# A change to a kernel

A Trainium2 kernel in raw Bass. Each change is traced through the code before it is run; then its result is given, and at the end why.

## The inputs

From the reference program:

~~~python
D_MODEL = 1024
BATCH = 1
SEQ = 256
DEPTH = 2
HEAD_DIM = 64
N_HEADS = D_MODEL // HEAD_DIM
MOBA_HEADS = N_HEADS // 2
DIL_HEADS = N_HEADS - MOBA_HEADS
MOBA_BLOCK = 256
MOBA_TOPK = 3
MOBA_QCHUNK = 16
DIL_PAIRS = ((128, 1), (512, 4), (2048, 16))
DIL_BLOCK = 128
NSA_HEADS = N_HEADS
NSA_GROUPS = 4
NSA_HPG = NSA_HEADS // NSA_GROUPS
NSA_CMP_LEN = 32
NSA_CMP_STRIDE = 16
NSA_CMP_HIDDEN = 2 * HEAD_DIM
NSA_SEL_BLOCK = 64
NSA_SEL_TOPN = 16
NSA_WINDOW = 512
NSA_WIN_BLOCK = 128
NSA_QCHUNK = 32
NSA_FORCE = 1.0e6
REL_BUCKETS = 32
REL_MAX_DIST = 2048
FFN_HIDDEN = -((-8 * D_MODEL) // (3 * 256)) * 256
PLE_DIM = 256
N_EVEN = (DEPTH + 1) // 2
N_ODD = DEPTH // 2
RMS_EPS = 1e-6
ATTN_SCALE = HEAD_DIM ** -0.5
F32 = jnp.float32
N_HEADS_2 = 8
N_KV_HEADS = 2
ATTN_WIDTH = N_HEADS_2 * HEAD_DIM
KV_WIDTH = N_KV_HEADS * HEAD_DIM
WINDOW = 128
BLOCK = 128
ROPE_DIM = HEAD_DIM // 4
ROPE_THETA = 500000.0
CONV_WIDTH = D_MODEL - ATTN_WIDTH
CONV_K = 3
N_EXPERT_GROUPS = 4
def setup_inputs(seed=0):
    out = dict(first_inputs(seed))
    for name, value in second_inputs(seed + 1).items():
        if name != "x":
            out[name + "_2"] = value
    return out
def setup_inputs(seed=0):
    import zlib
    import numpy as np
    out = dict(_drawn_inputs(seed))
    spreads = {}
    factors = {'norm_mix': 5.418,
     'norm_ffn': 2.821,
     'norm_ple': 8.0,
     'qn_moba': 8.0,
     'kn_moba': 8.0,
     'qn_dil': 8.0,
     'kn_dil': 8.0,
     'qn_nsa': 8.0,
     'kn_cmp': 8.0,
     'kn_slc': 8.0,
     'kn_win': 8.0,
     'cmp_k_pos': 7.999,
     'cmp_k_b1': 8.0,
     'cmp_k_b2': 8.0,
     'cmp_v_b1': 8.0,
     'cmp_v_b2': 5.48,
     'attn_sink_2': 8.0,
     'norm_attn_out_2': 4.325,
     'norm_conv_out_2': 4.967,
     'norm_ffn_2': 3.546,
     'b_router_group_2': 5.258,
     'b_router_expert_2': 4.737,
     'norm_final_2': 2.731}
    for name, (base, spread) in spreads.items():
        noise = np.random.default_rng([zlib.crc32(name.encode()), seed]).standard_normal(out[name].shape)
        drawn = base * np.exp(spread * noise) if base else spread * noise
        out[name] = jnp.asarray(drawn.astype(out[name].dtype))
    for name, factor in factors.items():
        out[name] = (out[name] * factor).astype(out[name].dtype)
    return out
~~~

## The kernel

This version passes the check below. Parts that the changes do not touch are left out, as marked.

~~~python
from contextlib import ExitStack
import concourse.bass as bass
from concourse import mybir
import numpy as np
F32 = mybir.dt.float32
F32R = mybir.dt.float32r
I32 = mybir.dt.int32
ALU = mybir.AluOpType
ACT = mybir.ActivationFunctionType
AX = mybir.AxisListType.X
P = 128
S = 256
NT = S // P
D = 1024
KC = D // P
HD = 64
# ... lines 17 to 25 left out
NE, NEG = 32, 4
DE = 512
W = 64
NS = 2 * S
NSP = NS + W
# ... lines 31 to 33 left out
JOBS = NE + NS // W
EPS = 1e-6
OFF = -1.0e30
# ... lines 37 to 39 left out
G_NORM = [0, 16, 32, 8, 24, 40, 48, 64, 56, 72]
G_ATT, G_CONV, G_CW, G_B1, PRM_ROWS = 80, 88, 96, 120, 122
H_POS, HEAD_ROWS = 8, 40
C_ID, C_TRI, C_I512, C_I32, C_I4, C_VALID, C_COS, C_SIN, C_SEL, C_W = 0, 128, 256, 768, 800, 804, 805, 821, 837, 897
def view(ap, off, dims):
    return bass.AP(tensor=ap.tensor, offset=ap.offset + off, ap=[list(ap.ap[0])] + [list(d) for d in dims])
def build(nc, A, out):
    ctx = ExitStack()
    with ctx:
# ... lines 49 to 56 left out
        xs = sb("xs", [P, NT, D])
        NBAND = 8
        with nc.sbuf_tensor("first_band", [P, NB], F32):
            with nc.sbuf_tensor("xsp", [P, 2, NT * D], F32R) as xsp:
# ... lines 61 to 63 left out
        with nc.sbuf_tensor("token_slots", [P, KC * NSP], F32):
            with nc.sbuf_tensor("selT", [P, 4, S], F32R) as selT:
                pass
        qkv = sb("qkv", [P, 6144])
        with nc.sbuf_tensor("windows", [P, 2, 8, 16 * 2 * NG], F32R) as windows:
            pass
        with nc.sbuf_tensor("pairs", [P, 16, S], F32R) as pairs:
# ... lines 71 to 76 left out
        xw = sb("xw", [P, KC, W])
        wr = sb("wr", [P, 2, KC, NEG + NE])
        cst = sb("cst", [P, C_W])
        ones = sb("ones", [P, P])
# ... lines 81 to 89 left out
        rms = sb("rms", [P, 256])
# ... lines 91 to 98 left out
        tab = sb("tab", [1, 2 * JOBS + 1], I32)
        pb = [ctx.enter_context(nc.psum_tensor(f"pb{i}", [P, 512], F32)) for i in range(8)]
# ... lines 101 to 148 left out
        qkf = qk[:, :, :].rearrange("p a b -> p (a b)")
        xsT = qkv[:, 0:KC * NSP].rearrange("p (k s) -> p k s", k=KC)
        gslot = rms[:, 152:156]
        def y_slots(half):
            return parts[:, (SPL0[2] + 1 + half) % SPL, :, :]
# ... lines 154 to 156 left out
        diag = [xs[:, 1, 2 * P + P * t:2 * P + P * (t + 1)] for t in range(NT)]
        rrow, rrow2 = (xw[:].rearrange("p k s -> p (k s)")[:, S * i:S * (i + 1)] for i in range(2))
        gsc = xs[:, 0, 0:512].rearrange("p (a b) -> p a b", a=2)
        gsel = qkf[:, 2560:3584].rearrange("p (t s) -> p t s", t=NT)
        rt = qkf[:, 0:2048]
# ... lines 162 to 172 stand in the diff
        rel_loaded = sem("rel_loaded")
        arrived = [[sem(f"arrived{g}_{i}") for i in range(RAW)] for g in (0, 1, 3)]
        arrived = [arrived[0], arrived[1], arrived[0], arrived[2]]
        hi_done = {g: sem(f"hi_done{g}") for g in (0, 2)}
        lo_done = {g: sem(f"lo_done{g}") for g in (0, 2)}
        used = [sem(f"used{g}") for g in range(4)]
        par2_loaded, p_loaded, p_ready = sem("par2_loaded"), sem("p_loaded"), sem("p_ready")
# ... lines 180 to 183 left out
        dch, ach, pch = sem("dve_chain"), sem("act_chain"), sem("pool_chain")
        sq_done, rstd_done = sem("sq_done"), sem("rstd_done")
# ... lines 186 to 189 left out
        op_ready, h_done = sem("op_ready"), sem("h_done")
# ... lines 191 to 209 left out
        pos_ready, tab_done, sel_done = sem("pos_ready"), sem("tab_done"), sem("sel_done")
        ga_ready, xsT_a, xsT_v = sem("ga_ready"), sem("xsT_a"), sem("xsT_v")
        gct_ready, gct_done = sem("gct_ready"), sem("gct_done")
        cx_done, yt_v, op_ready2 = sem("cx_done"), sem("yt_v"), sem("op_ready2")
        xw_ready, ys_done, gs_done, us_done, gt_ready, yt2_ready = ([sem(f"{n}{i}") for i in range(2)] for n in (
# ... lines 215 to 218 left out
        job_ready, job_cols = sem("job_ready"), sem("job_cols")
        yt_ready, yt_done = sem("yt_ready"), sem("yt_done")
        out_ready, stored = sem("out_ready"), sem("stored")
# ... lines 222 to 236 left out
        PJ = []
# ... lines 238 to 244 left out
        OPW, FFW, PLW, CMPW, CVW = {}, {}, {}, {}, {}
# ... lines 246 to 250 left out
        def add_ffn(f):
            gate, up, down = [], [], []
# ... lines 253 to 287 left out
        def gate_up(j):
            q0 = 2 if isinstance(j, int) and j == 0 else 0
            return [(q0 + 2 * m + hf, m, hf) for m in range(2) for hf in range(2)]
        def down_at(last):
            return 0 if last else 4
# ... lines 293 to 297 left out
        NEXT = {0: (0, PJ[0][0][0]), 1: (0, FFW[0][0][0]), 2: (0, PLW[0][0]), 3: (0, PJ[PJ_AT[1]][0][0]), 4: (0, FFW[1][0][0]),
# ... lines 299 to 383 left out
                {7: [(0, 0)], 9: [(0, 1), (1, 0)], 10: [(1, 1)], 11: [(2, 0)], 13: [(2, 1), (3, 0)], 16: [(3, 1)],
                 18: [(4, 0), (4, 1)]}]
        ST = [step_list(l) for l in range(4)]
# ... lines 387 to 392 stand in the diff
        ROOTS, ROOT_AT = [], {}
        def root(key, wait, col, n, width, parts=P):
            ROOT_AT[key] = len(ROOTS) + 1
            ROOTS.append((wait, col, n, parts, width))
        root(("norm", 0), (sq_done, 2), R_NORM[0], 2, D)
        for part in range(2):
            root(("head", 0, part), (hss, 2 * part + 2), R_HEAD[0] + 32 * part, 32, HD)
        for n in range(1, 4):
            root(("norm", n), (sq_done, 2 * n + 2), R_NORM[n], 2, D)
        for part in range(2):
            root(("head", 1, part), (hss, 4 + 2 * part + 2), R_HEAD[1] + 32 * part, 32 - 16 * part, HD)
        root("cmp", (ss_done, 1), R_CMP, 4, HD, NCMP)
        for n in range(4, 7):
            root(("norm", n), (sq_done, 2 * n + 2), R_NORM[n], 2, D)
        root(("mixed", 0), (yss_done, 1), R_ATT[0], 4, CW)
# ... lines 408 to 415 stand in the diff
        def par(dst, src):
            PARS.append((dst, src))
        for r0, name in ((0, "norm_mix"), (16, "norm_ffn"), (32, "norm_ple"), (48, "norm_mix_2"), (64, "norm_ffn_2")):
# ... lines 419 to 424 left out
        NPAR0 = len(PARS)
        for half in range(2):
            cols = slice(HD * half, HD * (half + 1))
# ... lines 428 to 442 left out
        def _(sp):
            sp.dma_start(h[:], A["x"][0].rearrange("(t p) d -> p t d", p=P)).then_inc(x_loaded, 16)
            def load(seg, i):
                dst, src, place, _, _ = stream[seg][i]
                if i >= RAW:
                    sp.wait_ge(lo_done[seg], i - RAW + 1)
                elif seg:
                    sp.wait_ge(used[1], at(more, 6, i - RAW + 1))
                sp.dma_start(dst, src).then_inc(arrived[seg][place], 16)
            ws = [[A[n][l] for n in ("w_expert_gate_2", "w_expert_up_2", "w_expert_down_2")] for l in range(2)]
            def load_job(l, j, e, q, m, hf):
                if isinstance(j, int) and 6 * j - 2 + q < RAW:
                    sp.wait_ge(lo_done[2 * l], len(stream[2 * l]) - RAW + 6 * j - 2 + q + 1)
                else:
                    sp.wait_ge(used[2 * l + 1], at(j, 6, q - 7))
# ... lines 458 to 461 left out
                sp.dma_start(raw[:, place, :].rearrange("p (k n) -> p k n", k=k), src).then_inc(arrived[2 * l + 1][place], 16)
            def expert(j):
                return sp.value_load(tab[0:1, bass.ds(j, 1)], min_val=0, max_val=NE - 1)
            for l in range(2):
# ... lines 466 to 470 left out
                sp.wait_ge(tab_done, l + 1)
                more = sp.value_load(tab[0:1, 2 * JOBS:2 * JOBS + 1], min_val=NS // W - 2, max_val=JOBS - 2)
                def step(j):
                    e, e1 = expert(at(j, 1, 0)), expert(at(j, 1, -1))
                    for q, m, hf in gate_up(j):
                        load_job(l, j, e, q, m, hf)
                    for hf in range(2):
                        load_job(l, j, e1, down_at(False) + hf, 2, hf)
                step(1)
                with sp.Fori(0, more) as j:
                    step(j)
                e1 = expert(at(more, 1, -1))
# ... lines 483 to 490 stand in the diff
                for q in range(q0, q1):
                    if q >= 2:
# ... lines 493 to 498 left out
            nc.gpsimd.memset(mhalf[:], -0.5).then_inc(pch, 1)
            for dst, src in PARS[NPAR0:]:
                nc.gpsimd.dma_start(dst, src).then_inc(par2_loaded, 16)
            for r, (wait, col, n, parts_n, width) in enumerate(ROOTS):
# ... lines 503 to 528 left out
                if r == ROOT_AT[("norm", 10)] - 1:
                    pool.wait_ge(yt_ready, 9)
                    nc.gpsimd.dma_start(gfin, A["norm_final_2"].rearrange("(a d) -> a d", a=1).broadcast_to([P, D]))\
                        .then_inc(par2_loaded, 16)
                for l in range(2):
                    if r == ROOT_AT[("mixed", l)] - 1:
                        pool.wait_ge(half_sq, 6 * (l + 1))
                        for n_add, width_add in ((1, 512), (2, 256)):
                            for x in (asq, gcT):
# ... lines 538 to 550 stand in the diff
            act.dma_start(cst[:], A["consts"]).then_inc(cst_loaded, 16)
            for dst, src in PARS[:NPAR0]:
                act.dma_start(dst, src).then_inc(par_loaded, 16)
# ... lines 554 to 557 left out
            def split_to(seg, n):
                while split[seg] < min(n, len(stream[seg])):
# ... lines 560 to 562 left out
                    if k >= SPL:
                        act.wait_ge(used[seg], k - SPL + 1)
                    elif seg and k:
                        act.wait_ge(op_ready2, 2 * k)
                    nc.scalar.activation(parts[:, (SPL0[seg] + k) % SPL, 0, 0:kk * nn], raw[:, place, 0:kk * nn],
                                         ACT.Copy).then_inc(hi_done[seg], 1)
                    split[seg] += 1
            def squares(n):
                if n:
                    act.wait_ge(h_done, 4 * n)
                else:
                    act.wait_ge(x_loaded, 16)
                for t in range(NT):
                    nc.scalar.activation(xs[:, t, :], h[:, t, :], ACT.Square,
                                         accum_out=rms[:, R_NORM[n] + t:R_NORM[n] + t + 1]).then_inc(sq_done, 1)
            def evac_half(n, half):
# ... lines 579 to 581 left out
                for c in range(4 * half, 4 * half + 4):
                    act.wait_ge(tp_ready, tp_turned(m) + c // 2 + 1)
                    src = turn_bank(n, c)[:, S * (c % 2):S * (c % 2 + 1)]
                    col = G_NORM[n]
                    nc.scalar.activation(xT[:, 0, c, :], src, ACT.Copy, scale=gT[:, col + c:col + c + 1]).then_inc(xT_a, 1)
            def turned(n):
                seg, first = NEXT[n] if n in NEXT else (0, 0)
# ... lines 589 to 597 left out
            def rows(n, b):
                act.wait_ge(row_ready, ROWS_AT[n] + 1)
                nc.scalar.activation(rrow, b[:, 0:S], ACT.Copy).then_inc(row_done, 1)
                if n >= 6:
                    nc.scalar.activation(rrow2, b[:, 0:S], ACT.Square).then_inc(row_done, 1)
            def evac_proj(layer, hi):
                seg = SEG[layer]
                for g in range(PJ_AT[layer], hi):
# ... lines 606 to 609 left out
                    if n == 48:
                        act.wait_ge(used[seg], halves[1] + 1)
                        nc.scalar.activation(gate_t, pb[2][0:n, 0:S], ACT.Copy).then_inc(win_a, 1)
                    act.wait_ge(pj_ready, g + 1)
                    act.wait_ge(rstd_done, ROOT_AT[("norm", N_PROJ[layer])])
                    d = qkv_t(0)[:, dst:dst + n] if layer < 2 else qkv2[:, 0, dst:dst + n]
                    x = pb[2][:, S:S + n] if n == 48 else pb[(2 * g) % 4][:, 0:n]
                    nc.scalar.activation(d, x, ACT.Copy, scale=rstd(N_PROJ[layer], 0)).then_inc(pj_a, 1)
# ... lines 618 to 621 left out
            def head_squares(layer, part, groups):
                act.wait_ge(pj_a, groups)
                act.wait_ge(pj_v, groups)
                for t in range(NT):
# ... lines 626 to 632 left out
                    nc.scalar.activation(dst, src, ACT.Square).then_inc(hsq, 1)
            def compress_in():
                for b in range(4):
                    act.wait_ge(cT_ready, 1)
                    kv, g = b // 2, 2 * (b % 2)
                    for odd, rows in enumerate((slice(0, HD), slice(HD, P))):
                        nc.scalar.activation(win_part(rows, kv, 0, g), win_rows(pb[4 + b], odd), ACT.Copy).then_inc(cT_rounded, 1)
# ... lines 640 to 652 left out
            def pair_hi(layer, i):
# ... lines 654 to 658 left out
                else:
                    l = layer - 2
                    nc.scalar.activation(asq[:, S * c:S * (c + 1)], src, ACT.Square).then_inc(half_sq, 1)
                    nc.scalar.activation(oT[0][:, c, :], src, ACT.Copy,
                                         scale=gT[:, G_ATT + 4 * l + c:G_ATT + 4 * l + c + 1]).then_inc(xT_a, 1)
# ... lines 664 to 672 left out
            def exps(layer, i):
# ... lines 674 to 684 left out
                for jb in range(2):
                    for t in range(NT):
                        col = 4 * g + 2 * jb + t
                        act.wait_ge(s_max, col + 1)
                        p = probs(g, jb, u.wide)[:, u.c0[t]:u.c0[t] + u.nk[t]]
                        nc.scalar.activation(p, p, ACT.Exp, scale=-1.0, bias=nmax[:, col:col + 1],
                                             accum_out=den[:, col:col + 1]).then_inc(e_done, 1)
# ... lines 692 to 710 left out
            def ffn(f):
                gate, up, down = FFW[f]
                for q in range(NQ):
                    split_to(0, up[q] + 1)
                    act.wait_ge(gsc_done, NQ * f + q + 1)
                    nc.scalar.activation(th, gsc, ACT.Tanh, scale=0.5).then_inc(th_done, 1)
# ... lines 717 to 720 left out
            def transpose_p(f):
                act.wait_ge(p_ready, f + 1)
                act.wait_ge(used[0], FFW[f][2][-1] + 1)
# ... lines 724 to 730 left out
            def ple(f):
# ... lines 732 to 734 left out
                for c in range(2):
                    for t in range(NT):
                        if t:
                            act.wait_ge(used[0], PLW[f][1][c][1] + 1)
# ... lines 739 to 741 left out
                        nc.scalar.activation(xs[:, t, 512 * c:512 * (c + 1)], pb[2 * c + t][:], ACT.Tanh,
                                             scale=rms[:, r:r + 1]).then_inc(ple_th, 1)
# ... lines 744 to 750 left out
            def mixer(l):
# ... lines 752 to 756 left out
                def squares_out(half):
                    act.wait_ge(y_done, 2 * l + half + 1)
# ... lines 759 to 780 left out
            def moe(l):
# ... lines 782 to 784 left out
                nc.scalar.activation(wrs[:, :, 0, :], wr[:, l, :, :], ACT.Copy).then_inc(wr_rounded, 1)
                turned(n)
                act.wait_ge(rstd_done, ROOT_AT[("norm", n)])
                for t in range(NT):
                    nc.scalar.activation(xsp[:, 0, D * t:D * (t + 1)], h[:, t, :], ACT.Copy, scale=rstd(n, t))\
# ... lines 790 to 794 left out
                for k in range(0, KC, 2):
                    act.wait_ge(ga_ready, KC * l + k + 1)
                    if k == 4:
# ... lines 798 to 810 stand in the diff
                    act.wait_ge(used[seg], at(j, 6, q - 1))
                    nc.scalar.activation(dst, pb[bank][:], ACT.Copy).then_inc(done[l], 1)
                def first_parts(j, back, m, dst):
                    act.wait_ge(gt_ready[l], at(j, 2, m + 1 - 2 * back))
                    nc.scalar.activation(dst.rearrange("p (k s) -> p k s", k=4),
                                         pb[2 + m][:].rearrange("p (k i s) -> p k i s", k=4, i=2)[:, :, 0, :],
                                         ACT.Copy).then_inc(eg_first[l], 1)
                def tanh(j, back):
                    act.wait_ge(g_added[l], at(j, 1, 1 - back))
                    nc.scalar.activation(ea, eg, ACT.Tanh, scale=0.5).then_inc(eth_done[l], 1)
                def results(j, back):
                    act.wait_ge(used[seg], at(j, 6, -2 if back == 2 else 0))
                    for c in range(2):
                        nc.scalar.activation(ys[:, 512 * c:512 * (c + 1)], pb[4 + c][:], ACT.Copy).then_inc(ys_done[l], 1)
                def to_slots(j, back):
                    s0 = act.value_load(tab[0:1, bass.ds(at(j, 1, JOBS - back), 1)], min_val=0, max_val=NS)
                    for b in range(2):
                        act.wait_ge(yt2_ready[l], at(j, 2, b + 1 - 2 * back))
                        nc.scalar.activation(ysT[:, 4 * b:4 * b + 4, bass.ds(s0, W)],
                                             pb[6 + b][:].rearrange("p (k i s) -> p k i s", k=4, i=2)[:, :, 0, :],
                                             ACT.Copy).then_inc(y_first[l], 1)
# ... lines 832 to 838 stand in the diff
                        first_parts(j, 1, 0, eg)
                        first_parts(j, 1, 1, eu)
                        tanh(j, 1)
                    if later:
                        to_slots(j, 2)
                    products(j, gs, gs_done, 0, g1)
                    products(j, us, us_done, 1, u1)
                step(0)
                step(1)
# ... lines 848 to 858 left out
                for i in range(8):
                    act.wait_ge(yt_ready, 8 * l + i + 1)
                    nc.scalar.activation(y_slots(i // 4)[:, 0, 512 * (i % 4):512 * (i % 4 + 1)], pb[4 + i % 4][:], ACT.Copy,
                                         scale=gslot[:, i % 4:i % 4 + 1]).then_inc(yt_done, 1)
# ... lines 863 to 869 left out
            for f in range(2):
# ... lines 871 to 877 left out
                if f == 0:
# ... lines 879 to 882 left out
                    for t in range(NT):
                        nc.scalar.activation(gates[:, t, :], qkv_t(t)[:, 2560:2608], ACT.Tanh, scale=0.5).then_inc(g_th, 1)
                    for kv in range(2):
                        act.wait_ge(used[0], CMPW[kv] + 1)
                        nc.scalar.activation(hidw[0:NWIN, kv, :], pb[kv][0:NWIN, 0:2 * P], ACT.Copy).then_inc(win_a, 1)
                        nc.scalar.activation(hidp[:, kv, :], pb[2 + kv][0:2, 0:2 * P], ACT.Copy).then_inc(win_a, 1)
                    act.wait_ge(gel_in, 1)
                    nc.scalar.activation(cmph[:, :, 2, 0:60], cmph[:, :, 1, 0:60], ACT.Tanh, scale=GELU).then_inc(gel_th, 1)
# ... lines 891 to 893 left out
            for l in range(2):
                mixer(l)
                out_splits(2 + l)
# ... lines 897 to 903 stand in the diff
            def setup():
                pe.wait_ge(par_loaded, 16 * NPAR0)
                nc.tensor.transpose(pb[0][:, 0:PRM_ROWS], prm[0:PRM_ROWS, 0, :], ident[0:PRM_ROWS, 0:PRM_ROWS])\
                    .then_inc(set_ready, 1)
            def setup_rest():
                pe.wait_ge(rel_loaded, 48)
                mm(pb[6][0:NH, :], relb[:], oneh, start=True, stop=True).then_inc(set_ready, 1)
                pe.wait_ge(par2_loaded, 16 * (len(PARS) - NPAR0))
# ... lines 912 to 918 left out
            def turn_half(n, half):
                if n:
                    pe.wait_ge(h_done, 4 * n + 2 * half - 2)
                else:
                    pe.wait_ge(x_loaded, 16)
                for c in range(4 * half, 4 * half + 4):
                    b = turn_bank(n, c)
                    for t in range(NT):
                        i = nc.tensor.transpose(b[:, S * (c % 2) + P * t:S * (c % 2) + P * (t + 1)],
                                                h[:, t, P * c:P * (c + 1)], ident)
                    if c % 2:
                        i.then_inc(tp_ready, 1)
# ... lines 931 to 939 left out
            def project(layer, m):
# ... lines 941 to 943 left out
                for g in range(PJ_AT[layer], PJ_AT[layer] + (6 if layer < 2 else 2)):
                    halves, n, _ = PJ[g]
                    if n == 48:
                        pe.wait_ge(pj_a, g - 1)
                        for hf, s in enumerate(halves):
# ... lines 949 to 952 left out
                            ins.then_inc(used[seg], 1)
                        continue
                    for hf, s in enumerate(halves):
# ... lines 956 to 959 left out
                        for t in range(NT):
# ... lines 961 to 967 left out
                            if t:
                                ins.then_inc(used[seg], 1)
# ... lines 970 to 1163 left out
            def ffn(f, m):
                gate, up, down = FFW[f]
# ... lines 1166 to 1220 left out
            def p_proj(f):
# ... lines 1222 to 1231 left out
                ins.then_inc(used[0], 1)
            def ple(f, m):
                wait_xT(m)
                for c in range(2):
                    for hf, s in enumerate(PLW[f][1][c]):
                        pe.wait_ge(lo_done[0], s + 1)
                        for t in range(NT):
# ... lines 1239 to 1241 left out
                            if t:
                                ins.then_inc(used[0], 1)
# ... lines 1244 to 1247 left out
            def compress():
# ... lines 1249 to 1251 left out
                for kv in range(2):
# ... lines 1253 to 1268 left out
                    ins.then_inc(used[0], 1)
# ... lines 1270 to 1290 left out
            def conv(l, i, halves=(0, 1)):
# ... lines 1292 to 1299 left out
                for q in halves:
                    for k in range(KC):
                        ins = three(pb[6 + i % 2][:, S * q:S * (q + 1)], xT, both(seg, s), k, k, slice(0, S),
                                    slice(P * q, P * (q + 1)), k == 0, k == KC - 1, flip=True)
                if 1 in halves:
                    ins.then_inc(used[seg], 1)
            def token_sums(l):
                pe.wait_ge(quad_done, 4 * (l + 1))
                for j, x in ((0, asq), (2, gcT)):
# ... lines 1309 to 1314 stand in the diff
                for k0, t in ((0, 0), (0, 1), (4, 0), (4, 1)):
# ... lines 1316 to 1321 stand in the diff
                            ins = mm(pb[t][:, 0:2 * (NEG + NE)], xT[:, i, k, P * t:P * (t + 1)],
# ... lines 1323 to 1328 stand in the diff
                    ins = mm(pb[1][0:NE, 0:P], a[t], ones[:], start=(t == 0), stop=(t == 1))
                ins.then_inc(cnt_ready, 1)
                pos = pb[2][:, 0:2 * NE]
                mm(pos, tri, asg0[:, NE:3 * NE], start=True, stop=False)
                mm(pos, ones[:], asg0[:, 0:2 * NE], start=False, stop=False)
                cm, wm = rt[0:NE, 512:640], rt[0:NE, 640:641]
                pe.wait_ge(cnt_done, 2 * l + 1)
# ... lines 1336 to 1349 stand in the diff
                            if group == 0:
                                if i == 0:
                                    pe.wait_ge(sel_done, 4 * l + t + 1)
# ... lines 1353 to 1355 left out
                            for k in range(4 * group, 4 * group + 4):
                                ins = mm(gather_bank(k)[:], view(xsp[:, i, :], D * t + 512 * (k // 4) + k % 4, [[4, P]]), sel[:, t, :],
# ... lines 1358 to 1360 left out
                def gates_turned():
# ... lines 1362 to 1369 left out
                    for c in range(4):
                        for t in range(NT):
                            ins = mm(pb[7][:, c:c + 1], gsel[:, t, P * c:P * (c + 1)], ones[:, 0:1], start=(t == 0), stop=(t == 1))
                    ins.then_inc(gct_ready, 1)
                seg = 2 * l + 1
# ... lines 1375 to 1388 stand in the diff
                        ins = nc.tensor.transpose(pb[2 + m][:, P * q:P * (q + 1)],
                                                  view(src, 256 * (q // 2) + q % 2, [[2, P]]), ident)
                    ins.then_inc(gt_ready[l], 1)
# ... lines 1392 to 1399 left out
                def down(j, back, q0):
                    pe.wait_ge(eh_done[l], at(j, 1, 1 - back))
                    for hf in range(2):
                        landed(j, q0 + hf)
                        w = job_weights(l, q0 + hf, SHAPES[2])
                        for c in range(2):
                            for k in range(2):
                                ins = mm(pb[4 + c][W * k:W * (k + 1), :], ehj[:, 2 * hf + k, :],
                                         w[:, k, 512 * c:512 * (c + 1)], start=(hf == 0), stop=(hf == 1))
                        ins.then_inc(used[seg], 1)
                def step(j):
# ... lines 1411 to 1429 stand in the diff
                with pe.Fori(0, more) as j:
                    step(j)
                turn(more, 1, 0, gs, gs_done)
                turn(more, 1, 1, us, us_done)
                results(more, 2)
                down(more, 1, down_at(True))
                results(more, 1)
                pe.wait_ge(yadd_done[l], at(more, 2, 1))
                def slots_turned(half, c):
                    for kk in range(4):
                        ins = nc.tensor.transpose(pb[4 + c][:, P * kk:P * (kk + 1)], ysT[:, 4 * half + kk, P * c:P * (c + 1)], ident)
# ... lines 1441 to 1460 stand in the diff
            turn_half(0, 1)
            project(0, 0)
            pe.wait_ge(set_done, 3)
# ... lines 1464 to 1485 left out
        def _(dve):
            v = nc.vector
            chain = [0]
            def link(ins):
                chain[0] += 1
                ins.then_inc(dch, 1)
                dve.wait_ge(dch, chain[0])
            def root_wait(key):
                dve.wait_ge(rstd_done, ROOT_AT[key])
# ... lines 1495 to 1516 left out
            def evac_half(n, half):
                m = M_NORM[n]
                for c in range(4 * half, 4 * half + 4):
# ... lines 1520 to 1522 left out
                    col = G_NORM[n]
                    v.scalar_tensor_tensor(xT[:, 1, c, :], src, gT[:, col + c:col + c + 1], hi, ALU.mult, ALU.subtract)\
                        .then_inc(xT_v, 1)
            def rows(n):
                root_wait(("norm", n))
                for t in range(NT):
                    v.tensor_scalar(diag[t], ident, rstd(n, t), None, ALU.mult).then_inc(diag_done, 1)
            def evac_proj(layer, hi):
                seg = SEG[layer]
                for g in range(PJ_AT[layer], hi):
# ... lines 1533 to 1545 left out
                    else:
                        dve.wait_ge(used[seg], halves[1] + 1)
                    root_wait(("norm", N_PROJ[layer]))
                    d = qkv_t(1)[:, dst:dst + n] if layer < 2 else qkv2[:, 1, dst:dst + n]
                    x = pb[3][:, S:S + n] if n == 48 else pb[(2 * g + 1) % 4][:, 0:n]
                    v.tensor_scalar(d, x, rstd(N_PROJ[layer], 1), None, ALU.mult).then_inc(pj_v, 1)
# ... lines 1552 to 1585 left out
            def reduce(layer, i):
# ... lines 1587 to 1591 left out
                for jb in range(2):
                    dve.wait_ge(s_ready, 2 * g + jb + 1)
                    for t in range(NT):
                        col = 4 * g + 2 * jb + t
# ... lines 1596 to 1674 left out
            def boundary(n, add):
                seg, first = NEXT[n]
# ... lines 1677 to 1695 left out
            def ffn(f):
                gate, up, down = FFW[f]
# ... lines 1698 to 1808 left out
            def conv_in(l, i):
                seg, x = SEG[2 + l], pb[6 + i % 2][:].rearrange("p (a b) -> p a b", a=2)
                dve.wait_ge(used[seg], conv_group(l, i) + 1)
                half = i % 2
# ... lines 1813 to 1887 left out
            def residual2(l):
# ... lines 1889 to 1900 left out
                for c in range(2):
                    for t in range(NT):
                        if t:
                            dve.wait_ge(used[seg], OPW[2 + l][c][1] + 1)
# ... lines 1905 to 1907 left out
                        v.scalar_tensor_tensor(hh, pb[2 * c + t][:], r[:, 2 + t:3 + t], hh, ALU.mult, ALU.add)\
                            .then_inc(h_done, 1)
# ... lines 1910 to 1914 left out
                    if c == 0:
                        v.memset(asg0[:, 0:NE], 0.0)
                        v.memset(xsT[:, :, NS:NSP], 0.0).then_inc(xsT_v, 1)
            def low_tokens(l, t):
                dve.wait_ge(xs_rounded, 2 * l + t + 1)
                v.scalar_tensor_tensor(xsp[:, 1, D * t:D * (t + 1)], h[:, t, :], rstd(7 + 2 * l, t),
                                       xsp[:, 0, D * t:D * (t + 1)].bitcast(F32), ALU.mult, ALU.subtract).then_inc(xsp_ready, 1)
            def route(l):
                root_wait(("norm", 7 + 2 * l))
                dve.wait_ge(rt_ready, l + 1)
                def cols(a, n):
# ... lines 1926 to 1970 left out
                cm, wm = rt[0:NE, 512:640], rt[0:NE, 640:641]
# ... lines 1972 to 1987 left out
                ja, jo, jv = jobs_work()
                c3 = rt[0:NE, 1152:1155]
                ij = cst[0:NE, C_I512:C_I512 + JOBS]
                link(v.tensor_copy(c3, pb[3][0:NE, 0:3]))
                v.scalar_tensor_tensor(jv, c3[:, 1:2], float(-W), c3[:, 0:1], ALU.mult, ALU.add)
                link(v.tensor_scalar(ja, ij, c3[:, 2:3], None, ALU.is_ge))
                v.scalar_tensor_tensor(jo, ij, c3[:, 1:2], ja, ALU.is_ge, ALU.subtract).then_inc(job_cols, 1)
                slots, prod = rt[:, 1900:1904], rt[:, 1536:1536 + 4 * NE]
                link(v.tensor_tensor(prod.rearrange("p (k m) -> p k m", k=2), ohs.rearrange("p (k m) -> p k m", k=2),
# ... lines 1997 to 2009 stand in the diff
                low_tokens(l, 1)
                def gate_rows(t):
                    link(v.tensor_scalar(gsel[:, t, :], i512, sl[0][:, t:t + 1], g1[:, t:t + 1], ALU.is_equal, ALU.mult))
# ... lines 2013 to 2016 left out
            def moe(l):
                seg = 2 * l + 1
                gate_rows = route(l)
                for k in range(1, KC, 2):
                    dve.wait_ge(ga_ready, KC * l + k + 1)
                    v.tensor_scalar(xsT[:, k, 0:NS], gather_bank(k)[:], gperm[:, l, k:k + 1], None, ALU.mult)\
                        .then_inc(xsT_v, 1)
                    if k % 4 == 3:
# ... lines 2025 to 2031 stand in the diff
                        dve.wait_ge(eg_first[l], at(j, 2, m + 1 - 2 * back))
                        d = dst.rearrange("p (k s) -> p k s", k=4)
# ... lines 2034 to 2054 left out
                def step(j):
                    later = not isinstance(j, int)
                    if later or j:
                        sums(j, 1)
                        hidden(j, 1)
                    else:
                        combine()
                    if later:
                        to_slots(j, 2)
# ... lines 2064 to 2073 left out
                def low_slots(i):
                    dve.wait_ge(yt_done, 8 * l + i + 1)
                    hi, lo = (y_slots(i // 4)[:, n, 512 * (i % 4):512 * (i % 4 + 1)] for n in range(2))
                    v.scalar_tensor_tensor(lo, pb[4 + i % 4][:], gslot[:, i % 4:i % 4 + 1], hi.bitcast(F32), ALU.mult, ALU.subtract)\
                        .then_inc(yt_v, 1)
                def add(c, t):
                    dve.wait_ge(op_ready2, 4 * l + 2 * c + t + 1)
                    hh = h[:, t, 512 * c:512 * (c + 1)]
                    v.tensor_tensor(hh, hh, pb[2 * c + t][:], ALU.add).then_inc(h_done, 1)
                for i in range(8):
                    low_slots(i)
# ... lines 2085 to 2094 stand in the diff
                    split_to(2, SPL)
            split_to(0, 1)
            evac_half(0, 0)
# ... lines 2098 to 2116 left out
                    attention(1)
            for l in range(2):
                mixer(l)
# ... lines 2120 to 2128 stand in the diff
    c[:, C_TRI:C_TRI + P] = np.triu(np.ones((P, P)), 1)
    c[:, C_I512:C_I512 + NS] = np.arange(NS)
    c[:, C_I32:C_I32 + NE] = np.arange(NE)
# ... lines 2132 to 2139 left out
    for col, f in ((C_COS, np.cos), (C_SIN, np.sin)):
# ... lines 2141 to 2152 left out
    window = np.where(np.abs(d) <= 128, 0.0, OFF).astype(np.float32)
# ... lines 2154 to 2176 left out
~~~

## The check

Each version is built for the chip and then run in the instruction-level simulator with its race detector on. The run must end, and the outputs must be finite and agree with the reference within bounds. A version can fail by a data race, a semaphore race, a deadlock, NaN or inf, wrong values, a read of memory that it has not written, or a refusal by the build. The simulator fills memory that was never written with NaN and refuses most reads of bytes that still belong to an earlier tile. The race detector takes semaphore waits and drains, with what follows from them, as order. Queue order serves between TensorE's matmuls and transposes, except in the row-tile case below; on another engine it does not order a compute instruction's write after an earlier compute instruction's read, whatever the distance. It also counts as data races, when nothing orders them, two engines on one PSUM bank and 32-partition quadrant, reads included; two matmuls from different row tiles of one tiling mode into one bank and quadrant; and two Pool instructions in which different Q7 cores both read or both write the same 16 partitions, the cores being counted from each operand's start partition. A wait on an engine's compute instruction covers its earlier compute instructions. Most reads of SBUF or PSUM bytes last written under another tensor's name are refused, padding included.

## Change 1, to the kernel above

~~~diff
--- before.py
+++ after.py
@@ -162,11 +162,12 @@
         gtmp = qkf[:, 2048:2560]
         asg0 = rt[:, 1280:1376]
         def gather_bank(k):
-            return pb[4 + k] if k < 4 else pb[k - 4]
+            return pb[(0, 1, 4, 5, 6, 7, 2, 3)[k]]
         gs, us, ys = qkf[:, 0:512], qkf[:, 512:1024], qkf[:, 1024:2048]
         eg, ea, eu, eh = (qkf[:, 2048 + 256 * i:2304 + 256 * i] for i in range(4))
         ehj = eh.rearrange("p (j s) -> p j s", j=DE // P)
         gfin = qkf[:, 0:D]
+        hg = [qkf[:, D * (t + 1):D * (t + 2)] for t in range(NT)]
         x_loaded = sem("x_loaded")
         par_loaded = sem("par_loaded")
         cst_loaded = sem("cst_loaded")
@@ -387,6 +388,7 @@
         ST_AT = [sum(len(z) for z in ST[:l]) for l in range(5)]
         R_NORM = [2 * n for n in range(11)]
         R_HALF = {2: 146, 5: 148}
+        R_FIRST = 150
         R_HEAD = {0: 22, 1: 86}
         R_CMP = 134
         R_ATT = [138, 142]
@@ -408,8 +410,8 @@
         for n in range(7, 9):
             root(("norm", n), (sq_done, 2 * n + 2), R_NORM[n], 2, D)
         root(("mixed", 1), (yss_done, 2), R_ATT[1], 4, CW)
-        for n in range(9, 11):
-            root(("norm", n), (sq_done, 2 * n + 2), R_NORM[n], 2, D)
+        root(("norm", 9), (sq_done, 20), R_NORM[9], 2, D)
+        root(("norm", 10), (sq_done, 24), R_NORM[10], 2, D)
         PARS = []
         def rstd(n, t):
             return rms[:, R_NORM[n] + t:R_NORM[n] + t + 1]
@@ -483,8 +485,10 @@
                 for hf in range(2):
                     load_job(l, more, e1, down_at(True) + hf, 2, hf)
             sp.wait_ge(out_ready, 2)
-            sp.dma_start(out[0].rearrange("(t p) d -> p t d", p=P), xs[:]).then_inc(stored, 16)
-            sp.wait_ge(stored, 16)
+            sp.dma_start(out[0, 0:P, :], xs[:, 0, :]).then_inc(stored, 16)
+            sp.wait_ge(out_ready, 3)
+            sp.dma_start(out[0, P:S, 0:512], xs[:, 1, 0:512]).then_inc(stored, 16)
+            sp.wait_ge(stored, 48)
         @block.gpsimd
         def _(pool):
             def bands(q0, q1):
@@ -538,13 +542,21 @@
                                 nc.gpsimd.tensor_tensor(x[:, 0:width_add], x[:, 0:width_add], x[:, width_add:2 * width_add],
                                                         ALU.add).then_inc(quad_done, 1)
                             pool.wait_ge(quad_done, 4 * l + 2 * n_add)
+                last = r == len(ROOTS) - 1
+                if last:
+                    pool.wait_ge(sq_done, 22)
+                    first = rms[:, R_FIRST:R_FIRST + 2]
+                    nc.gpsimd.tensor_scalar(first, first, 1.0 / D, EPS, ALU.mult, ALU.add).then_inc(pch, 1)
+                    pool.wait_ge(pch, r + 2)
                 pool.wait_ge(*wait)
                 a = rms[0:parts_n, col:col + n]
-                if width == D:
+                if last:
+                    nc.gpsimd.scalar_tensor_tensor(a, a, 1.0 / D, first, ALU.mult, ALU.add).then_inc(pch, 1)
+                elif width == D:
                     nc.gpsimd.tensor_scalar(a, a, 1.0 / D, EPS, ALU.mult, ALU.add).then_inc(pch, 1)
                 else:
                     nc.gpsimd.tensor_scalar(a, a, float(width * EPS), None, ALU.add).then_inc(pch, 1)
-                pool.wait_ge(pch, r + 2)
+                pool.wait_ge(pch, r + 3 if last else r + 2)
                 nc.gpsimd.tensor_tensor(a, a, mhalf[0:parts_n, 0:n], ALU.pow).then_inc(rstd_done, 1)
         @block.scalar
         def _(act):
@@ -798,13 +810,16 @@
                         more = act.value_load(tab[0:1, 2 * JOBS:2 * JOBS + 1], min_val=NS // W - 2, max_val=JOBS - 2)
                     nc.scalar.activation(xsT[:, k, 0:NS], gather_bank(k)[:], ACT.Copy,
                                          scale=gperm[:, l, k:k + 1]).then_inc(xsT_a, 1)
-                act.wait_ge(xsT_a, 4 * (l + 1))
-                act.wait_ge(xsT_v, 5 * (l + 1))
+                    if k % 4 == 2:
+                        act.wait_ge(xsT_a, 5 * l + (2 if k == 2 else 5))
+                        act.wait_ge(xsT_v, 5 * l + (3 if k == 2 else 5))
+                        ins = nc.scalar.activation(xw[:, k - 2:k + 2, :], xsT[:, k - 2:k + 2, 0:W], ACT.Copy)
+                        ins.then_inc(xsT_a if k == 2 else xw_ready[l], 1)
                 def window(j):
                     s0 = act.value_load(tab[0:1, bass.ds(at(j, 1, JOBS), 1)], min_val=0, max_val=NS)
                     if not isinstance(j, int):
                         act.wait_ge(used[seg], at(j, 6, -4))
-                    elif j:
+                    else:
                         act.wait_ge(used[seg], 4)
                     nc.scalar.activation(xw[:], xsT[:, :, bass.ds(s0, W)], ACT.Copy).then_inc(xw_ready[l], 1)
                 def products(j, dst, done, bank, q):
@@ -832,7 +847,8 @@
                 def step(j):
                     later = not isinstance(j, int)
                     g0, g1, u0, u1 = (q for q, _, _ in gate_up(j))
-                    window(j)
+                    if later or j:
+                        window(j)
                     if later:
                         results(j, 2)
                     if later or j:
@@ -897,7 +913,17 @@
                 moe(l)
                 if l == 0:
                     turned(8)
-            squares(10)
+            for c in range(2):
+                for t in range(NT):
+                    act.wait_ge(h_done, 43 + t if c else 42)
+                    col = (R_NORM[10] if c else R_FIRST) + t
+                    cols = slice(512 * c, 512 * (c + 1))
+                    nc.scalar.activation(xs[:, t, cols], h[:, t, cols], ACT.Square, accum_out=rms[:, col:col + 1]).then_inc(sq_done, 1)
+            act.wait_ge(out_ready, 1)
+            act.wait_ge(rstd_done, ROOT_AT[("norm", 10)])
+            nc.scalar.activation(xs[:, 1, 512:], hg[1][:, 512:], ACT.Copy, scale=rstd(10, 1)).then_inc(ach, 1)
+            act.wait_ge(ach, 1)
+            act.dma_start(out[0, P:S, 512:], xs[:, 1, 512:]).then_inc(stored, 16)
         @block.tensor
         def _(pe):
             mm = nc.tensor.matmul
@@ -1309,6 +1335,9 @@
                     for t in range(NT):
                         ins = mm(pb[2][:, j + t:j + t + 1], x[:, P * t:P * (t + 1)], ones[:, 0:1], start=True, stop=True)
                 ins.then_inc(yss_ready, 1)
+            def spin(n):
+                for _ in range(n):
+                    mm(pb[7][:, 0:2 * P], ones[:], cst[:, 0:2 * P], start=True, stop=True)
             def moe(l):
                 wait_half(7 + 2 * l)
                 pe.wait_ge(wr_ready, l + 1)
@@ -1316,6 +1345,7 @@
                     if (k0, t) == (0, 1):
                         turn_half(7 + 2 * l, 1)
                     if (k0, t) == (4, 0):
+                        spin(2)
                         wait_xT(10 + 3 * l)
                     for k in range(k0, k0 + 4):
                         for i in range(2):
@@ -1323,6 +1353,7 @@
                                      wrs[:, k, :, :].rearrange("p i n -> p (i n)"), start=(k == 0 and i == 0),
                                      stop=(k == KC - 1 and i == 1))
                 ins.then_inc(rt_ready, 1)
+                spin(10)
                 a = [asg0[:, NE * (t + 1):NE * (t + 2)] for t in range(NT)]
                 pe.wait_ge(as_done, l + 1)
                 for t in range(NT):
@@ -1336,14 +1367,15 @@
                 mm(pos, cm, view(tri[0:NE, :], 0, [[0, 2], [1, NE]]), start=False, stop=True)
                 mm(pb[3][0:NE, 0:1], tri[0:NE, 0:NE], cm[:, 0:1], start=True, stop=True)
                 pe.wait_ge(cnt_done, 2 * l + 2)
+                mm(pb[3][0:1, 128:129], wm, ones[0:NE, 0:1], start=True, stop=True)
                 mm(pb[3][0:NE, 1:2], tri[0:NE, 0:NE], wm, start=True, stop=True)
                 mm(pb[3][0:NE, 2:3], tri[0:NE, 0:NE], wm, start=True, stop=False)
                 mm(pb[3][0:NE, 2:3], ident[0:NE, 0:NE], wm, start=False, stop=True).then_inc(pos_ready, 1)
-                mm(pb[1][0:1, 128:129], wm, ones[0:NE, 0:1], start=True, stop=True)
                 pe.wait_ge(job_cols, l + 1)
                 ja, jo, jv = jobs_work()
-                mm(pb[1][0:1, 0:JOBS], ones[0:NE, 0:1], ja, start=True, stop=True)
-                mm(pb[1][0:1, 64:64 + JOBS], jv, jo, start=True, stop=True).then_inc(job_ready, 1)
+                mm(pb[3][0:1, 0:JOBS], ones[0:NE, 0:1], ja, start=True, stop=True)
+                mm(pb[3][0:1, 64:64 + JOBS], jv, jo, start=True, stop=True).then_inc(job_ready, 1)
+                spin(3)
                 for group in range(2):
                     for t in range(NT):
                         for i in range(2):
@@ -1375,14 +1407,15 @@
                 more = pe.value_load(tab[0:1, 2 * JOBS:2 * JOBS + 1], min_val=NS // W - 2, max_val=JOBS - 2)
                 def landed(j, q):
                     pe.wait_ge(arrived[seg][job_place(l, q)], at(j, 16, 0 if q < 2 else 16))
-                def products(j, q, m, hf):
+                def products(j, q, m, hf, done=1):
                     landed(j, q)
                     w = job_weights(l, q, SHAPES[m])
                     for k in range(4):
                         rows = slice(W * (k % 2), W * (k % 2 + 1))
                         ins = mm(pb[m][rows, :], xw[:, 4 * hf + k, :], w[:, k, :], start=(hf == 0 and k < 2),
                                  stop=(hf == 1 and k >= 2))
-                    ins.then_inc(used[seg], 1)
+                    if done:
+                        ins.then_inc(used[seg], done)
                 def turn(j, back, m, src, done):
                     pe.wait_ge(done[l], at(j, 1, 1 - back))
                     for q in range(4):
@@ -1411,19 +1444,22 @@
                     later = not isinstance(j, int)
                     halves = gate_up(j)
                     pe.wait_ge(xw_ready[l], at(j, 1, 1))
-                    if later or j:
-                        turn(j, 1, 0, gs, gs_done)
+                    turn(j, 1, 0, gs, gs_done)
                     products(j, *halves[0])
-                    if later or j:
-                        turn(j, 1, 1, us, us_done)
+                    turn(j, 1, 1, us, us_done)
                     products(j, *halves[1])
                     if later:
                         results(j, 2)
                     products(j, *halves[2])
                     products(j, *halves[3])
-                    if later or j:
-                        down(j, 1, down_at(False))
-                step(0)
+                    down(j, 1, down_at(False))
+                first = gate_up(0)
+                pe.wait_ge(xsT_a, 5 * l + 3)
+                products(0, *first[0])
+                products(0, *first[2], done=0)
+                pe.wait_ge(xw_ready[l], 1)
+                products(0, *first[1], done=2)
+                products(0, *first[3])
                 gates_turned()
                 pe.wait_ge(gct_done, 3 * l + 3)
                 step(1)
@@ -1441,20 +1477,23 @@
                     ins.then_inc(yt_ready, 1)
                 for c in range(4):
                     slots_turned(0, c)
-                for half in range(2):
+                def into_tokens(half, t, sc):
+                    pe.wait_ge(yt_v, 8 * l + 4 * half + sc + 1)
+                    for i in range(2):
+                        ins = mm(pb[2 * half + t][:], selT[:, sc, P * t:P * (t + 1)],
+                                 y_slots(half)[:, i, 512 * sc:512 * (sc + 1)], start=(sc == 0 and i == 0),
+                                 stop=(sc == 3 and i == 1))
+                    if sc == 3:
+                        ins.then_inc(op_ready2, 1)
+                for sc in range(4):
+                    for t in range(NT):
+                        into_tokens(0, t, sc)
+                    slots_turned(1, sc)
+                for t in range(NT):
                     for sc in range(4):
-                        pe.wait_ge(yt_v, 8 * l + 4 * half + sc + 1)
-                        for t in range(NT):
-                            for i in range(2):
-                                ins = mm(pb[2 * half + t][:], selT[:, sc, P * t:P * (t + 1)],
-                                         y_slots(half)[:, i, 512 * sc:512 * (sc + 1)], start=(sc == 0 and i == 0),
-                                         stop=(sc == 3 and i == 1))
-                            if sc == 3:
-                                ins.then_inc(op_ready2, 1)
-                        if half == 0:
-                            slots_turned(1, sc)
-                        elif sc == 1 and l == 0:
-                            turn_half(8, 0)
+                        into_tokens(1, t, sc)
+                    if t == 0 and l == 0:
+                        turn_half(8, 0)
             pe.wait_ge(cst_loaded, 16)
             turn_half(0, 0)
             setup()
@@ -1997,13 +2036,14 @@
                                      view(pb[2][:, :], 0, [[0, 2], [1, 2 * NE]]), ALU.mult))
                 link(v.tensor_reduce(slots, prod.rearrange("p (k n) -> p k n", n=NE), AX, ALU.add))
                 sl = [slots[:, 0:2], slots[:, 2:4]]
-                dve.wait_ge(job_ready, l + 1)
-                link(v.tensor_scalar(tab[0:1, 0:JOBS], pb[1][0:1, 0:JOBS], float(NE - 1), None, ALU.min))
-                link(v.scalar_tensor_tensor(tab[0:1, JOBS:2 * JOBS], cst[0:1, C_I512:C_I512 + JOBS], float(W),
-                                            pb[1][0:1, 64:64 + JOBS], ALU.mult, ALU.add))
-                v.tensor_scalar(tab[0:1, 2 * JOBS:2 * JOBS + 1], pb[1][0:1, 128:129], -2.0, None, ALU.add).then_inc(tab_done, 1)
                 i512 = cst[:, C_I512:C_I512 + NS]
                 for t in range(NT):
+                    if t:
+                        dve.wait_ge(job_ready, l + 1)
+                        link(v.tensor_scalar(tab[0:1, 0:JOBS], pb[3][0:1, 0:JOBS], float(NE - 1), None, ALU.min))
+                        link(v.scalar_tensor_tensor(tab[0:1, JOBS:2 * JOBS], cst[0:1, C_I512:C_I512 + JOBS], float(W),
+                                                    pb[3][0:1, 64:64 + JOBS], ALU.mult, ALU.add))
+                        v.tensor_scalar(tab[0:1, 2 * JOBS:2 * JOBS + 1], pb[3][0:1, 128:129], -2.0, None, ALU.add).then_inc(tab_done, 1)
                     link(v.tensor_scalar(sel[:, t, :], i512, sl[0][:, t:t + 1], None, ALU.is_equal))
                     v.scalar_tensor_tensor(sel[:, t, :], i512, sl[1][:, t:t + 1], sel[:, t, :].bitcast(F32), ALU.is_equal, ALU.add)\
                         .then_inc(sel_done, 1)
@@ -2025,7 +2065,7 @@
                         gate_rows(k // 4)
                 more = dve.value_load(tab[0:1, 2 * JOBS:2 * JOBS + 1], min_val=NS // W - 2, max_val=JOBS - 2)
                 dve.sem_inc(yadd_done[l], 1)
-                dve.wait_ge(xsT_a, 4 * (l + 1))
+                dve.wait_ge(xsT_a, 5 * (l + 1))
                 dve.wait_ge(xsT_v, 5 * (l + 1))
                 def sums(j, back):
                     for m, dst in enumerate((eg, eu)):
@@ -2085,10 +2125,21 @@
                     if i == 5:
                         add(0, 0)
                         add(0, 1)
+                def with_gain(t):
+                    return v.tensor_tensor(hg[t], h[:, t, :], gfin, ALU.mult)
                 if l == 0:
                     evac_half(8, 0)
+                else:
+                    dve.wait_ge(par2_loaded, 16 * (len(PARS) - NPAR0 + 1))
                 add(1, 0)
+                if l:
+                    dve.wait_ge(h_done, 43)
+                    with_gain(0)
                 add(1, 1)
+                if l:
+                    dve.wait_ge(h_done, 44)
+                    with_gain(1).then_inc(out_ready, 1)
+                    dve.wait_ge(out_ready, 1)
                 if l == 0:
                     split_to(2, 2)
                     evac_half(8, 1)
@@ -2120,9 +2171,8 @@
                 residual2(l)
                 moe(l)
             root_wait(("norm", 10))
-            dve.wait_ge(par2_loaded, 16 * (len(PARS) - NPAR0 + 1))
-            for t in range(NT):
-                v.scalar_tensor_tensor(xs[:, t, :], h[:, t, :], rstd(10, t), gfin, ALU.mult, ALU.mult).then_inc(out_ready, 1)
+            v.tensor_scalar(xs[:, 0, :], hg[0], rstd(10, 0), None, ALU.mult).then_inc(out_ready, 1)
+            v.tensor_scalar(xs[:, 1, 0:512], hg[1][:, 0:512], rstd(10, 1), None, ALU.mult).then_inc(out_ready, 1)
 def shape_constants():
     c = np.zeros((P, C_W), np.float32)
     c[:, C_ID:C_ID + P] = np.eye(P)
~~~

### Trace

1. Hunks in order.
- `gather_bank` becomes banks 0,1,4,5 for k 0..3 and 6,7,2,3 for k 4..7; `hg` is added over `qkf` 1024..3071.
- `R_FIRST = 150` is added. Roots: norm 9 on `sq_done` 20, norm 10 on `sq_done` 24.
- SP: output stores are split, with `out_ready` 2 and 3 and `stored` 48.
- Pool: the last root adds `first` and takes one more `pch`.
- ACT: `xw` for job 0 is filled in two halves, `xsT_a` is 5 per layer, `window(0)` is gone.
- ACT: `squares(10)` becomes four half squares on `h_done` 42, 43, 44, then a scaled quarter and a store.
- PE: `spin` on `pb[7]`; job matmuls move from `pb[1]` to `pb[3]`; job 0 products are reordered with `done=0` and `done=2`; `into_tokens` is added.
- DVE: table writes move into t = 1; `with_gain` waits on `h_done` 43 and 44; the final scaling is split.

2. Gather banks. Could group 0 overwrite pending data? At t = 0 it writes banks 0,1,4,5. DVE reads the job columns from `pb[3]`, and `pb[2]` before `slots`. Group 0 at t = 1 waits `sel_done` 4l+2, an increment that follows the three table writes on DVE. Group 1 writes 6,7,2,3 only after that. Banks 2 and 3 are safe.

3. Job columns in `pb[3]`. JOBS = 32 + 8 = 40, so the columns are 0..39, 64..103 and 128. DVE copies `pb[3][0:NE, 0:3]` into `c3` with `link` before `job_cols`, on which PE waits before overwriting 0..39. Column 128 is written before the later starts; by the Trainium skill on PSUM, a start clears bits and not data. It survives.

4. Table timing. The t = 1 `link` on `sel` follows the write of `tab[2*JOBS]`, so a wait on DVE's chain also covers it before DVE's `value_load`. PE's load follows the `sel_done` 4l+2 wait. Both loads are ordered.

5. `xw` halves. Per layer `xsT_a` counts k=0 (1), k=2 (2), first copy (3), k=4 (4), k=6 (5). `xsT_v` counts the memset (1), then k=1,3,5,7 (5). The first copy waits 5l+2 and 5l+3, which covers chunks 0..3 and the reads of banks 0 and 1. PE waits `xsT_a` 5l+3 before writing banks 0 and 1. The second copy waits 5l+5 on both, and PE waits `xw_ready` 1. DVE's 5(l+1) agrees.

6. Job 0 products. `gate_up(0)` is (2,0,0),(3,0,1),(4,1,0),(5,1,1). Execution goes q 2, 4, 3, 5, and `used` runs 1, 1, 3, 4. Job 1 loads of q 2..5 wait q-1 = 1..4; value 2 arrives only once q3 and q4 are both done. `window(1)` waits 4. No slot is released early. The start flags fall on hf = 0 for both banks. The Trainium skill lists compute semaphore increments as by 1; whether the build takes `then_inc(..., 2)` is not settled by printed lines.

7. `spin`. `spin(10)` and `spin(3)` come after `wait_xT`, so pending evacuations are finished. `spin(2)` sits between `turn_half(7 + 2 * l, 1)` and `wait_xT(10 + 3 * l)`. Does the second half turn into `pb[7]`? The body of `turn_bank` is left out. If it does, PE writes a bank ACT and DVE still read. This stays possible, not shown.

8. `into_tokens`. Half 0 waits `yt_v` 8l+1..4 and `slots_turned(1, sc)` follows each wait. Half 1 goes t = 0 over sc 0..3, then `turn_half(8, 0)`, then t = 1. `op_ready2` reaches 4l+1,2,3,4 in the order `add` expects. `turn_half(8, 0)` waits 4*8-2 = 30, met by `add(0, *)`. No cycle arises here.

9. `h_done` at the end. Which value stands after the last add? `squares(n)` waits 4n, and `turn_half(n, half)` waits 4n-2 and 4n. `residual2` gives 4 increments (c, t over 2 by 2), and `add` gives 4 per MoE. Stage 7 is complete at 28, 8 at 32, 9 at 36. After MoE 1: `add(0,0)` 37, `add(0,1)` 38, `add(1,0)` 39, `add(1,1)` 40.

10. Could hidden increments lift the total to 44? The passing version ran `squares(10)` on `h_done` 40, reading all of `h` on ACT. Had four increments still been due at 40, the final DVE adds would write `h` unordered against those squares, a data race. The stage 9 waits of 34 and 36 would be too weak likewise if an extra four had come earlier. So the passing version fixes the total at 40, and no hunk adds an increment of `h_done`.

11. Following the new waits in layer l = 1. DVE issues `add(1, 0)`, bringing the count to 39, then executes `dve.wait_ge(h_done, 43)`. Only DVE's own later instruction, `add(1, 1)`, would raise it, and only to 40. DVE stops. ACT's first half square waits 42 with the count at 39, so ACT stops too. `sq_done` stays at 20, Pool waits for 22, and `out_ready` stays 0, so SP waits for ever at `out_ready` 2.

12. Remaining places. The `pch` values are consistent: the first add of the last root reaches r + 2 and the second r + 3. `out_ready` 1, 2, 3 and `stored` 48 match three increments and three stores. `gfin` covers `qkf` 0..1023 and `hg` 1024..3071, disjoint.

13. Weighing. The unsatisfied `h_done` waits hold on every schedule. The `pb[7]` overlap of step 7 depends on an unseen bank map, and the increment of 2 on builder behaviour. The forecast is that the run reaches the second MoE's final adds and stops there, with DVE waiting for 43 on a semaphore that stands at 39.

Verdict before the run: it deadlocks (chance of passing: 14 in 100).

### Result

The version was refused by the build.

~~~text
ValueError: I-851: Engine Pool is invalid for TensorScalarPtr instruction. Must be DVE. A scalar_tensor_tensor runs only on the Vector engine (DVE), and the compiler refuses the program. Use nc.vector.scalar_tensor_tensor
  line 2224, in kernel: build(nc, args, out)
  line 492, in build: @block.gpsimd
  line 554, in _: nc.gpsimd.scalar_tensor_tensor(a, a, 1.0 / D, first, ALU.mult, ALU.add).then_inc(pch, 1)
~~~

## Trying a fix

The build refuses `nc.gpsimd.scalar_tensor_tensor(a, a, 1.0 / D, first, ...)`: that form runs only on DVE. The change added it to combine the two half sums of the last root. A repair can supply their scaled sum with Pool's printed `tensor_scalar` and `tensor_tensor` forms. Scaling on ACT by `D ** -0.5` = 1/32 before Square makes each accumulated half already divided by D; Pool adds EPS early and needs one late addition, so its `pch` counts stay. Steps 9 to 11 of the trace also hold for the new `h_done` waits: the old final wait was 4 * 10 = 40, and the four last adds reach 37 to 40. Waits for 42, 43 and 44 can never be met and become 38, 39 and 40.

~~~diff
--- before.py
+++ after.py
@@ -547,10 +547,10 @@
                     pool.wait_ge(sq_done, 22)
                     first = rms[:, R_FIRST:R_FIRST + 2]
-                    nc.gpsimd.tensor_scalar(first, first, 1.0 / D, EPS, ALU.mult, ALU.add).then_inc(pch, 1)
+                    nc.gpsimd.tensor_scalar(first, first, EPS, None, ALU.add).then_inc(pch, 1)
                     pool.wait_ge(pch, r + 2)
                 pool.wait_ge(*wait)
                 a = rms[0:parts_n, col:col + n]
                 if last:
-                    nc.gpsimd.scalar_tensor_tensor(a, a, 1.0 / D, first, ALU.mult, ALU.add).then_inc(pch, 1)
+                    nc.gpsimd.tensor_tensor(a, a, first, ALU.add).then_inc(pch, 1)
                 elif width == D:
                     nc.gpsimd.tensor_scalar(a, a, 1.0 / D, EPS, ALU.mult, ALU.add).then_inc(pch, 1)
@@ -916,8 +916,9 @@
             for c in range(2):
                 for t in range(NT):
-                    act.wait_ge(h_done, 43 + t if c else 42)
+                    act.wait_ge(h_done, 39 + t if c else 38)
                     col = (R_NORM[10] if c else R_FIRST) + t
                     cols = slice(512 * c, 512 * (c + 1))
-                    nc.scalar.activation(xs[:, t, cols], h[:, t, cols], ACT.Square, accum_out=rms[:, col:col + 1]).then_inc(sq_done, 1)
+                    nc.scalar.activation(xs[:, t, cols], h[:, t, cols], ACT.Square, scale=D ** -0.5,
+                                         accum_out=rms[:, col:col + 1]).then_inc(sq_done, 1)
             act.wait_ge(out_ready, 1)
             act.wait_ge(rstd_done, ROOT_AT[("norm", 10)])
@@ -2134,9 +2135,9 @@
                 add(1, 0)
                 if l:
-                    dve.wait_ge(h_done, 43)
+                    dve.wait_ge(h_done, 39)
                     with_gain(0)
                 add(1, 1)
                 if l:
-                    dve.wait_ge(h_done, 44)
+                    dve.wait_ge(h_done, 40)
                     with_gain(1).then_inc(out_ready, 1)
                     dve.wait_ge(out_ready, 1)
~~~

Pool then runs only printed forms, with `pch` at r + 2 and r + 3 as before, and 1/32 is exact, so the mean square is unchanged apart from summation order. The lowered waits match the last adds one by one. Remaining risks are the PE increment of 2, the `spin` writes to `pb[7]` before `wait_xT`, the unseen use of `ach`, and an `h_done` total resting on left-out lines. Passing is somewhat more likely than not. Chance of passing: 62 in 100.

The patched version passed the check.

The pass confirms that Pool takes the two replacement forms and that the run ends with waits of 38, 39 and 40; it was not run on a chip. The patch cures the refusal and keeps the early Pool step, the split squares and the overlap with the last adds. No run tested the `h_done` hunks alone, so the deadlock with 42, 43 and 44 is argued, not shown. The count of 40 rests partly on left-out lines.

## Why change 1 failed

The deciding rule is the message's own: `scalar_tensor_tensor` is built for the Vector engine alone, and the build refuses it while Pool's instructions are being made, before any semaphore matters. Before the change Pool prepared each root with one `tensor_scalar` and had no second tensor to add in that step, so it did not need the form.

A second rule concerns the `h_done` waits: a wait for a count above all the increments that can come before it never ends, and an engine held in a wait cannot itself supply the missing count by an increment that stands later in its own program. The old `squares(10)` waited for the final total, and no printed hunk adds an increment.

On a chip. The build refuses this version, so no program exists and nothing reaches a chip.

The trace in hindsight. Step 12 was incomplete. Its `pch` counts (r + 2, then r + 3) are right, but it never asked whether `nc.gpsimd` may issue `scalar_tensor_tensor`. In the printed lines every other `scalar_tensor_tensor` is a `v.` call, while Pool computes with `tensor_scalar`, `tensor_tensor` and `memset`. This made the new call the one to check.

Steps 9 to 11 describe a second fault, which no run showed, since the build refused first. The patched version passes with the lowered waits, which agrees with those steps without testing them alone. The forecast of step 13, that the run reaches the second MoE's final adds, did not hold, and neither did the verdict. It looked for a stop at run time where a build refusal comes before any run.

The lines doubted in steps 6 and 7, `done=2` and `spin(2)`, stand unchanged in the patched version, so neither is a fault under the check.

To carry over. When a change adds an instruction kind to an engine that did not issue it before, here `scalar_tensor_tensor` on Pool, check that the engine accepts that kind before tracing semaphores. A refusal by the build comes ahead of any deadlock at run time.
